# A change to a kernel

A Trainium2 kernel in raw Bass. Each change is traced through the code before it is run; then its result is given, and at the end why.

## The inputs

From the reference program:

~~~python
D_MODEL = 1024
BATCH = 1
SEQ = 512
DEPTH = 2
CHUNK = 64
N_A_LAYERS = DEPTH // 2
N_B_LAYERS = DEPTH - N_A_LAYERS
A_HEADS = 8
A_HEAD_K = 128
A_HEAD_V = 128
A_QK_WIDTH = A_HEADS * A_HEAD_K
A_V_WIDTH = A_HEADS * A_HEAD_V
A_CONV = 4
A_CONV_WIDTH = 2 * A_QK_WIDTH + A_V_WIDTH
A_IN_WIDTH = 2 * A_QK_WIDTH + 2 * A_V_WIDTH + 2 * A_HEADS
B_HEADS = 16
B_HEAD_DIM = 64
B_WIDTH = B_HEADS * B_HEAD_DIM
LEFT_CHUNKS = 8
BAND = (LEFT_CHUNKS + 1) * CHUNK
REL_CLIP = 256
FFN_DIM = 2816
FFN_CONV = 3
EPS = 1e-6
NEG_INF = -1e30
DEPTH_2 = 1
N_HEADS_SB = 8
HEAD_DIM_SB = 64
D_SB = N_HEADS_SB * HEAD_DIM_SB
N_GROUPS_SGU = 8
GROUP_DIM_SGU = 64
D_SGU = N_GROUPS_SGU * GROUP_DIM_SGU
SGU_CHUNK = 128
Q_BLOCK = 128
IN_WIDTHS = (D_SB, D_SB, D_SB, D_SB, D_SGU, D_SGU, D_SGU, D_MODEL, D_MODEL)
D_IN = 4 * D_SB + 3 * D_SGU + 2 * D_MODEL
_drawn_inputs = setup_inputs
def setup_inputs(seed=0):
    out = dict(first_inputs(seed))
    for name, value in second_inputs(seed + 1).items():
        if name != "x":
            out[name + "_2"] = value
    return out
def setup_inputs(seed=0):
    import zlib
    import numpy as np
    out = dict(_drawn_inputs(seed))
    spreads = {}
    factors = {'a_out_norm': 4.032,
     'kv_norm': 8.0,
     'b_norm': 8.0,
     'b_rel_bias': 5.647,
     'f_norm': 2.693,
     'f_conv_b': 5.509,
     'sgu_ln_g_2': 3.434,
     'sgu_ln_b_2': 3.077,
     'b_spatial_2': 2.938}
    for name, (base, spread) in spreads.items():
        noise = np.random.default_rng([zlib.crc32(name.encode()), seed]).standard_normal(out[name].shape)
        drawn = base * np.exp(spread * noise) if base else spread * noise
        out[name] = __import__('jax').numpy.asarray(drawn.astype(out[name].dtype))
    for name, factor in factors.items():
        out[name] = (out[name] * factor).astype(out[name].dtype)
    return out
~~~

## The kernel

This version passes the check below. Parts that the changes do not touch are left out, as marked.

~~~python
from contextlib import ExitStack
import concourse.bass as bass
from concourse import mybir
F32 = mybir.dt.float32
F32R = mybir.dt.float32r
ALU = mybir.AluOpType
ACT = mybir.ActivationFunctionType
AX_X = mybir.AxisListType.X
P = 128
S = 512
D = 1024
KD = D // P
# ... lines 13 to 17 left out
PAIRS = 8
SBP = 4
# ... lines 20 to 40 left out
FROM_ONE_DVE = ("gy_ready", "mg_lo_ready", "mg_ready", "mixed_read", "ob_lo_ready", "sk_o_ready")
# ... lines 42 to 46 left out
def at(steps, name):
    return steps.index(name) + 1
# ... lines 49 to 64 left out
        which = 0 if kc == 8 else 1
# ... lines 66 to 72 left out
def build(nc, xT, w8, w11, w_gates, consts, vecs, a_log, dt_bias, rel_flip, ln_gb, w_spat, b_spat, outT,
          last_stage="out"):
    st = plan()
    stages = ORDER[:ORDER.index(last_stage) + 1]
    ctx = ExitStack()
    with ctx:
# ... lines 79 to 101 left out
        def ev(name):
            if name not in made:
                made[name] = ctx.enter_context(nc.semaphore(name))
            return made[name]
# ... lines 106 to 175 left out
        ext = r.sb("ext", [2 * PAIRS, EXT])
        relf = r.sb("relf", [2 * PAIRS, 513])
# ... lines 178 to 181 left out
        ob_hi = r.sb("ob_hi", [P, PAIRS, S], F32R)
        ob_lo = r.sb("ob_lo", [P, PAIRS, S], F32R)
# ... lines 184 to 193 left out
        at_vs = r.sb("at_vs", [P, NC, 2, 2, 64], F32R)
        at_o = r.sb("at_o", [P, S])
# ... lines 196 to 230 left out
        acc = ctx.enter_context(nc.psum_tensor("acc", [P, 3, S], F32))
# ... lines 232 to 234 left out
        pd = ctx.enter_context(nc.psum_tensor("pd", [P, S], F32))
        ext_dram = nc.dram_tensor("ext_dram", [2 * PAIRS, EXT], F32, kind="Internal").ap()
        bias_dram = nc.dram_tensor("bias_dram", [2 * PAIRS, P, S], F32, kind="Internal").ap()
# ... lines 238 to 243 left out
        acc_done, acc_free = ev("acc_done"), ev("acc_free")
# ... lines 245 to 250 left out
        for name, after in zip(stages, stages[1:]):
# ... lines 252 to 255 left out
        def bank(s, j):
            if s is st["stick_z"] and j >= 2:
                return [acc[:, 2, :], pa[:, 0, :]][j - 2]
            return acc[:, j % s.slots, :]
# ... lines 260 to 263 left out
        def chunks(ap):
            return ap.rearrange("p (t q) -> p t q", t=NC)
# ... lines 266 to 281 left out
        def _(sp):
            def load_x(n):
                part = slice(X_PARTS[n], X_PARTS[n + 1])
# ... lines 285 to 288 left out
            for name in stages:
# ... lines 290 to 314 left out
                if name == "attn":
# ... lines 316 to 318 left out
                    def double_k(i, e):
                        if (i, e) > (0, 0):
                            sp.wait_ge(ev("k_doubled"), 16 * (2 * i + e))
                        sp.wait_ge(ev("kq_lo_ready"), 4 * i + 2 * e + 1)
                        own, other = slice(64 * e, 64 * e + 64), slice(64 - 64 * e, P - 64 * e)
                        sp.dma_start(at_ks[other, e, :, :].bitcast(F32), at_ks[own, e, :, :].bitcast(F32)).then_inc(ev("k_doubled"), 16)
# ... lines 325 to 333 left out
                    for i in range(PAIRS - 1):
                        if i + 3 < PAIRS:
                            load_tile(i + 3, 0)
                        if i == PAIRS - 2 and "b_out" in stages:
# ... lines 338 to 341 left out
                        if i + 3 < PAIRS:
# ... lines 343 to 346 left out
                if name == "b_out":
                    sp.wait_ge(ev("ob_lo_ready"), PAIRS + 1)
# ... lines 349 to 360 left out
        def _(pool):
# ... lines 362 to 378 left out
            pool.dma_start(bias_dram, bass.AP(ext_dram.tensor, P - 1, [[EXT, 2 * PAIRS], [-1, P], [1, S]])
# ... lines 380 to 382 left out
            pool.dma_start(bias_dram[:, 0:64, S - 64:S].rearrange("h p x -> p h x"),
                           negs[:].unsqueeze(1).to_broadcast([64, 2 * PAIRS, 64])).then_inc(ev("bias_table"), 16)
# ... lines 385 to 388 left out
            if "attn" in stages:
                pool.wait_ge(ev("bias_table"), 48)
                pool.wait_ge(acc_free, st["attn"].first)
                for n in range(2 * PAIRS):
# ... lines 393 to 397 left out
            if "stick" in stages:
                pool.wait_ge(acc_free, st["stick_z"].first)
                moved = ((slice(0, LAST), slice(0, LAST)), (slice(LAST, LAST + 1), slice(P - 1, P)), (slice(LAST + 1, P), slice(LAST, P - 1)))
                for to, of in moved:
                    pool.dma_start(order[to, 0:3, :], consts[of, C_SUF:C_NEGD + 1:2, :]).then_inc(ev("tables_landed"), 16)
                for e in range(2):
                    other = slice(64 - 64 * e, P - 64 * e)
# ... lines 405 to 431 left out
        def _(pe):
# ... lines 433 to 469 left out
            def norm(n):
                pe.wait_ge(ev("ssq_added"), KD * (n + 1))
                mm(pd[:], ones, ssq[:], start=True, stop=True).then_inc(ev("norm_sum"), 1)
# ... lines 473 to 477 left out
            for n in range(WAKING):
                mm(pd[:], rr[:, 0, :], rr[:].rearrange("p t q -> p (t q)"), start=True, stop=True)
            s = st["delta"]
            for k in range(KD + 3):
                if k < KD:
# ... lines 483 to 485 left out
                    mm(acc[:, 2, :], wg_hi[:, k, :], xhi[:, k, :], start=(k == 0), stop=False)
                    mm(acc[:, 2, :], wg_hi[:, k, :], xlo[:, k, :], start=False, stop=False)
                    m = mm(acc[:, 2, :], wg_lo[:, k, :], xhi[:, k, :], start=False, stop=(k == KD - 1))
# ... lines 489 to 542 left out
            def levels(i, last):
# ... lines 544 to 546 left out
                for n in range(NL):
# ... lines 548 to 565 left out
                    for t in range(NC):
# ... lines 567 to 570 left out
                        else:
                            m = mm(pd[0:64, t * 64:t * 64 + 64], xm[:, t, 0:64], tt[:, t, 64:P], start=True, stop=True)
# ... lines 573 to 578 left out
            def delta(i, last, last_qkv=False):
# ... lines 580 to 591 left out
                for t in range(NC):
                    q = slice(t * P, t * P + P)
                    if t > 0:
                        pe.wait_ge(ev("state_ready"), i * (NC - 1) + t)
                        mm(pb[:, q], kn[:, q], state[:], start=True, stop=True).then_inc(ev("ks_done"), 1)
                        mm(acc[:, 2, q], state[:], qe[:, q], start=True, stop=False)
# ... lines 598 to 608 left out
                    if t < NC - 1:
                        mm(pd[:, q], kend[:, t, :], vn[:, t, :], start=True, stop=True).then_inc(ev("s_done"), 1)
                    m = mm(acc[:, 2, q], vn[:, t, :], gd[:, t, 1, :], start=(t == 0), stop=True)
# ... lines 612 to 620 left out
                mm(pd[:], ones, sq_o[:], start=True, stop=True).then_inc(ev("o_sums"), 1)
# ... lines 622 to 650 left out
            def ffn(layer, m, n):
# ... lines 652 to 657 left out
                    for j in range(s.n):
                        tile(s, i, j)
                s = st[f"down{layer}"]
                pe.wait_ge(acc_free, s.first - 1)
                with pe.Fori(0, s.bodies) as i:
                    for j in range(s.n):
                        pe.wait_ge(w_lo_ready, s.number(i, j) + 1)
                        if j < 2:
                            pe.wait_ge(ev("hid_lo_ready"), KF * layer + KH * (j + 1))
                        if j % 2 == 0:
                            pe.wait_ge(acc_free, s.number(i, j) - 2)
                        product(s, j, acc[:, j // 2, :], hid_hi, hid_lo, 0, KH, x_at=(j % 2) * KH,
                                first=0 if j % 2 == 0 else -1, last=KH - 1 if j % 2 else -1
                                ).then_inc(acc_done, 1)
            def pieces(s, i, done, upto, last_x=(xhi, xlo)):
                while done < upto:
                    j, k0 = done // KD, done % KD
                    k1 = min(KD, k0 + upto - done)
                    tile(s, i, j, *(last_x if j == 2 else (xhi, xlo)), k0=k0, k1=k1)
                    done += k1 - k0
            def attention(n):
                s = st["attn"]
                units = 8 * PAIRS
                opening(s, 2, 0)
                norm(n)
                pe.wait_ge(acc_free, s.first)
                opening(s, 3, 1, a=xq_hi, b=xq_lo)
                tile(s, 0, 2)
                def dense(done, upto):
                    while done < upto:
# ... lines 688 to 694 stand in the diff
                    o = st["b_out"]
                    for c in range(done, upto):
                        j, k = (c // (KD - 2), c % (KD - 2)) if c < 2 * (KD - 2) else (c - 2 * (KD - 2), KD - 2)
                        pe.wait_ge(ev("ob_lo_ready"), k + 2)
                        tile(o, 0, j, ob_hi, ob_lo, k0=k, k1=k + 1)
                whole, lead = 3 * KD * (PAIRS - 1), 3
                def fill(step, half):
                    done, upto = [min(whole, 3 * n + lead) for n in (step, step + 1)]
                    cut = min(whole, done + 2)
                    if done < whole:
                        dense(*((cut, upto) if half else (done, cut)))
                    elif half:
                        first = -(-(whole - lead) // 3)
                        next_dense(*((n - first) * 14 // (units + 3 - first) for n in (step, step + 1)))
                def turn_v(i):
                    pe.wait_ge(acc_free, s.number(i, 2) + 1)
                    for t in range(NC):
                        m = turn(acc[:, 2, t * P:t * P + P], at_v[:, t * P:t * P + P], ident)
                    m.then_inc(ev("at_v_turned"), 1)
                def scores(u):
                    i, e, b = u // 8, u % 8 // 4, u % 4
                    if b == 0:
                        pe.wait_ge(ev("kq_lo_ready"), 4 * i + 2 * e + 2)
                        pe.wait_ge(ev("k_doubled"), 16 * (2 * i + e + 1))
                    if u >= 2:
                        pe.wait_ge(ev("biased"), u - 1)
                    out, q = pa[:, u % 2, 0:(b + 1) * P], at_qs[:, e, b * P:b * P + P]
                    mm(out, q, at_ks[:, e, 0, 0:(b + 1) * P], start=True, stop=False)
                    mm(out, q, at_ks[:, e, 1, 0:(b + 1) * P], start=False, stop=True).then_inc(ev("scores_done"), 1)
                dense(0, lead)
                turn_v(0)
                scores(0)
                for step in range(units + 3):
                    if step + 1 < units:
                        scores(step + 1)
                    fill(step, 0)
                    if 2 <= step < units + 2:
                        u, b = step - 2, (step - 2) % 4
                        pe.wait_ge(ev("prob_ready"), u + 1)
                        if u >= 2:
                            pe.wait_ge(ev("pt_lo_ready"), u - 1)
                        for k in range(b + 1):
                            m = turn([pb, pc][u % 2][:, k * P:k * P + P], prob[:, u % 3, k * P:k * P + P], ident)
                        m.then_inc(ev("prob_turned"), 1)
                    fill(step, 1)
# ... lines 740 to 746 stand in the diff
                            v = at_vs[:, k, n % 2, :, :].rearrange("p a d -> p (a d)")
                            p = slice(4 * k, 3 * k + 4)
                            mm(pd[:, k * P:S], v, pt_hi[:, p, :].rearrange("p b q -> p (b q)"), start=(k == 0), stop=False)
                            m = mm(pd[:, k * P:S], v, pt_lo[:, p, :].rearrange("p b q -> p (b q)"), start=False, stop=(k == 3))
                        m.then_inc(ev("pv_done"), 1)
                    if step % 8 == 0 and 0 < step < units:
                        turn_v(step // 8)
            def stick():
                s = st["stick"]
                units = 8 * SBP
                pieces(s, 0, 0, 3 * KD)
                pe.wait_ge(ev("heads_zeroed"), 7)
                def dense(done, upto):
                    while done < upto:
                        i, j, k0 = 1 + done // (3 * KD), done % (3 * KD) // KD, done % KD
                        k1 = min(KD, k0 + upto - done)
                        if j == 1 and k0 == 0:
                            pe.wait_ge(ev("sk_vt_ready"), i)
                        if i < SBP:
                            tile(s, i, j, k0=k0, k1=k1)
                        else:
                            tile(st["sgu"], 0, j, k0=k0, k1=k1)
                        done += k1 - k0
                def upto(step):
                    whole = 3 * KD * (SBP - 1)
                    if 3 * (step + 2) <= whole:
                        return 3 * (step + 2)
                    first = whole // 3 - 2
                    return whole + (step - first) * 3 * KD // (units + 3 - first)
                def turn_v(i):
                    pe.wait_ge(acc_free, s.number(i, 1) + 1)
                    for t in range(NC):
                        m = turn(acc[:, 1, t * P:t * P + P], sk_v[:, t * P:t * P + P], ident)
# ... lines 780 to 783 left out
                for step in range(units + 4):
                    if step < units:
# ... lines 786 to 795 left out
                    if step >= 4:
# ... lines 797 to 802 left out
                        for c0, c1 in zip(cuts, cuts[1:]):
                            m = mm(pd[:, c0 * P:c1 * P], sk_vt[:, e, i % 2, k, :],
# ... lines 805 to 810 left out
                    if 2 <= step < units + 2:
# ... lines 812 to 818 left out
                    if step % 8 == 6 and step < units - 8:
# ... lines 820 to 844 left out
            def merge():
                s = st["merge"]
                def both_up(i, start=False):
                    pe.wait_ge(w_lo_ready, s.number(i, 2) + 1)
                    pe.wait_ge(acc_free, s.number(i, 2) - 2)
                    product(s, 2, acc[:, 2, :], ya_hi, ya_lo, 0, 4, last=3)
# ... lines 851 to 871 left out
            if "b_out" in stages:
                pe.wait_ge(ev("ob_lo_ready"), PAIRS + 1)
# ... lines 874 to 905 left out
        def _(act):
            A = nc.scalar.activation
            tables = nc.scalar.preload_act_table_set
            def cast(s, i, j):
                act.wait_ge(raw_landed[j], i * 16 + 16 * (s.landed[j] + 1))
                A(split(s, j, 0), raw(s, j), ACT.Copy).then_inc(w_hi_ready, 1)
# ... lines 912 to 924 left out
            def split_x(m, gain, hi, k):
                A(hi[:, k, :], h[:, k, :], ACT.Copy, scale=gain[:, k, :]).then_inc(ev("x_hi_ready"), 1)
# ... lines 927 to 935 left out
            def root(n):
                act.wait_ge(ev("norm_sum"), n + 1)
                A(rstd[:], pd[:], ACT.Ln, bias=eps_d, scale=1.0 / D).then_inc(ev("norm_ln"), 1)
# ... lines 939 to 945 left out
            for n, name in enumerate(FROM_ONE_ACT):
                A(begun[:, 8 + n:9 + n], eps_d, ACT.Copy).then_inc(ev(name), 1)
            s = st["delta"]
            act.wait_ge(ev("gains_landed"), 16)
            for k in range(KD):
                if k in X_PARTS:
                    act.wait_ge(ev(f"x_landed{X_PARTS.index(k)}"), 16)
# ... lines 953 to 956 left out
                if k == 0:
                    act.wait_ge(ev("wg_landed"), 16)
                    act.wait_ge(ev("zeroed"), 2)
                    A(wg_hi[:, :, 0:16], wg[:], ACT.Copy).then_inc(ev("wg_hi_ready"), 1)
# ... lines 961 to 968 left out
            def conv_newest(j, head, i):
                w = vec[:, V_ACONV + 32 * (j - 1):V_ACONV + 32 * j].rearrange("p (h t) -> p h t", t=4)
                act.wait_ge(acc_free, s.number(i, j) + 1)
                A(ys[:, j - 1, :], tmp[:, j % 2, :], ACT.Copy, scale=w[:, head, 3:4]).then_inc(ev("conv_newest"), 1)
            def silu(i, j):
# ... lines 974 to 978 left out
                A(kq[:, :, 1, :] if j == 1 else ys[:, j - 1, :], chunks(ys[:, 0, :]) if j == 1 else ys[:, j - 1, :], ACT.Silu
# ... lines 980 to 983 left out
            def square_q(i):
# ... lines 985 to 987 left out
                A(chunks(sq[:, 0, :]), kq[:, :, 1, :], ACT.Square, scale=EPS ** 0.5 * P).then_inc(ev("q_squared"), 1)
# ... lines 989 to 1018 left out
            def kend_of(i):
                act.wait_ge(ev("k_turned"), i + 1)
                for t in range(NC):
                    x = A(kend[:, t, :], pb[:, t * P:t * P + P], ACT.Copy, scale=kes[:, i, t:t + 1])
                x.then_inc(ev("kend_ready"), 1)
            def bv_of(i):
                act.wait_ge(ev("v_turned"), i + 1)
                for t in range(NC):
                    x = A(bv[:, t, :], pc[:, t * P:t * P + P], ACT.Copy, scale=beta[:, i, t:t + 1])
# ... lines 1028 to 1031 left out
            def delta(i, last, last_qkv=False):
# ... lines 1033 to 1051 left out
                def vn_of(t):
                    act.wait_ge(ev("v_done"), i * NC + (t + 1))
                    A(vn[:, t, :], pc[:, t * P:t * P + P], ACT.Copy).then_inc(ev("vn_ready"), 1)
# ... lines 1055 to 1068 left out
                A(sq_o[:], acc[:, 2, :], ACT.Square).then_inc(ev("o_squared"), 1)
                A(osb[:], acc[:, 2, :], ACT.Copy)
# ... lines 1071 to 1073 left out
                A(ro[:], pd[:], ACT.Ln, bias=eps_q, scale=1.0 / P).then_inc(ev("o_ln"), 1)
# ... lines 1075 to 1081 left out
                A(o_hi[:, i, :], oy[:], ACT.Copy).then_inc(ev("o_hi_ready"), 1)
# ... lines 1083 to 1120 left out
                                    act.wait_ge(ev("ssq2_added"), i * per + m)
                                A(tmp_more[:, 0, :], h[:, i * per + m, :], ACT.Square, scale=gains(G_FIN)[:, i * per + m, :]
                                  ).then_inc(ev("hg_squared"), 1)
                        if end:
                            cast_ahead(s, i, j, last)
                each(act, s.bodies, body)
            def ffn(layer, n, after, gain):
                s = st[f"up{layer}"]
                w = vec[:, V_FCONV + 132 * layer:V_FCONV + 132 * layer + 132].rearrange("p (g f t) -> p g f t", g=2, t=3)
                wb = vec[:, V_FBIAS + 44 * layer:V_FBIAS + 44 * layer + 44].rearrange("p (g f a) -> p g f a", g=2, a=1)
                tables("silu_and_others")
                def body(i, last):
                    for j in range(4):
                        f, g = i * 2 + j // 2, j % 2
                        cast_ahead(s, i, j, last)
                        act.wait_ge(acc_free, s.number(i, j) + 1)
                        A(fy[:, j, :], tmp[:, j % 2, :], ACT.Identity, scale=w[:, g, f, 2:3], bias=wb[:, g, f, :]
                          ).then_inc(ev("ffn_newest"), 1)
                        if g == 1:
                            act.wait_ge(ev("ffn_conv"), i * 4 + (2 * KF * layer + j))
                            A(fy[:, j - 1, :], fy[:, j - 1, :], ACT.Silu).then_inc(ev("gate_silu"), 1)
                            act.wait_ge(ev("hid_ready"), f + (KF * layer + 1))
                            A(hid_hi[:, f, :], fy[:, j, :], ACT.Copy).then_inc(ev("hid_hi_ready"), 1)
                each(act, s.bodies, body)
                residual(f"down{layer}", n, after, gain)
            def attention():
                s = st["attn"]
                units = 8 * PAIRS
                def head_hi(i, e, j):
                    own = slice(64 * e, 64 * e + 64)
                    act.wait_ge(acc_free, s.number(i, j) + 1)
# ... lines 1152 to 1164 stand in the diff
                head_hi(0, 0, 1)
# ... lines 1166 to 1182 stand in the diff
                        A(prob[:, u % 3, 0:w], prob[:, u % 3, 0:w], ACT.Exp, bias=nmax[:, u % 8:u % 8 + 1], scale=-1.0,
                          accum_out=psum_[:, u % 8:u % 8 + 1]).then_inc(ev("prob_exp"), 1)
                    if 1 <= step < units + 1:
                        u, w = step - 1, ((step - 1) % 4 + 1) * P
                        act.wait_ge(ev("prob_rsum"), u + 1)
                        A(prob[:, u % 3, 0:w], prob[:, u % 3, 0:w], ACT.Copy, scale=psum_[:, u % 8:u % 8 + 1]).then_inc(ev("prob_ready"), 1)
                    if 2 <= step < units + 2:
                        u, b = step - 2, (step - 2) % 4
                        act.wait_ge(ev("prob_turned"), u + 1)
# ... lines 1192 to 1204 stand in the diff
                        if r in (2, 5, 7) and i < PAIRS - 2:
                            cast_ahead(s, i + 1, (2, 5, 7).index(r), False)
                    if step == units - 12:
                        act.wait_ge(acc_done, s.number(PAIRS - 1, 0) + 1)
# ... lines 1209 to 1215 stand in the diff
            def stick():
                s = st["stick"]
                tables("natural_log_exp_and_others")
                for j in range(3):
                    cast_ahead(s, 0, j, False)
                act.wait_ge(ev("heads_zeroed"), 4)
                units = 8 * SBP
                def turned_v(i):
                    act.wait_ge(ev("sk_v_turned"), i + 1)
                    for e in range(2):
                        x = A(sk_vt[:, e, i % 2, :, 64 * e:64 * e + 64], chunks(acc[:, 1, :])[:, :, 64 * e:64 * e + 64], ACT.Copy)
                    x.then_inc(ev("sk_vt_ready"), 1)
                turned_v(0)
                for step in range(units + 5):
                    i, v = step // 8, step % 8
                    if step < units:
                        u, e, k = step, step % 2, 3 - step % 8 // 2
                        g = slice(SEG[k], SEG[k] + (4 - k) * P)
                        act.wait_ge(ev("logits_done"), u + 1)
                        A(zs[:, e, g], pa[:, u % 2, 0:(4 - k) * P], ACT.Copy).then_inc(ev("zs_ready"), 1)
                    if 1 <= step < units + 1:
                        u, e, k = step - 1, (step - 1) % 2, 3 - (step - 1) % 8 // 2
                        g = slice(SEG[k], SEG[k] + (4 - k) * P)
                        act.wait_ge(ev("z_abs"), u + 1)
                        A(sw[:, e, g], sw[:, e, g], ACT.Exp, scale=-1.0).then_inc(ev("z_exp"), 1)
                        act.wait_ge(ev("z_exp"), u + 1)
                        A(sw[:, e, g], sw[:, e, g], ACT.Ln, bias=1.0).then_inc(ev("z_ln"), 1)
                    if 3 <= step < units + 3:
                        u, e, k = step - 3, (step - 3) % 2, 3 - (step - 3) % 8 // 2
                        g = slice(SEG[k], SEG[k] + (4 - k) * P)
                        act.wait_ge(ev("dmasked"), u + 1)
                        A(sw[:, e, g], zs[:, e, g], ACT.Exp).then_inc(ev("sw_ready"), 1)
                    if i < SBP - 1 and v in (2, 5, 7):
                        if v == 7:
                            turned_v(i + 1)
                        cast_ahead(s, i + 1, (2, 5, 7).index(v), i + 1 == SBP - 1)
                    if step >= 12 and v == 4:
                        n = step // 8 - 1
                        act.wait_ge(ev("sk_o_ready"), n + 2)
                        A(ya_hi[:, n, :], sk_o[:], ACT.Copy).then_inc(ev("ya_hi_ready"), 1)
            def gating():
                s = st["sgu"]
                def body(i, last):
# ... lines 1259 to 1275 left out
                    A(yb_hi[:, i, :], gy[:], ACT.Copy).then_inc(ev("yb_hi_ready"), 1)
                each(act, GPP, body)
            def merge():
                s = st["merge"]
                tables("sigmoid_and_others")
                def body(i, last):
# ... lines 1282 to 1293 left out
                    A(mg_hi[:, i, :], mg[:, 0, :], ACT.Copy).then_inc(ev("mg_hi_ready"), 1)
# ... lines 1295 to 1315 left out
            if "stick" in stages:
                act.wait_ge(ev("norm_sum"), n + 1)
                A(rstd1, pd[:], ACT.Ln, bias=eps_d, scale=1.0 / D).then_inc(ev("norm_ln"), 1)
# ... lines 1319 to 1347 left out
        def _(dve):
# ... lines 1349 to 1351 left out
            def low(s, i, j):
                dve.wait_ge(w_hi_ready, s.number(i, j) + 1)
                tt_(split(s, j, 1), raw(s, j), split(s, j, 0).bitcast(F32), ALU.subtract).then_inc(w_lo_ready, 1)
            def low_ahead(s, i, j, last):
                if j + s.slots < s.n:
                    low(s, i, j + s.slots)
                elif not last:
                    low(s, i + 1, j + s.slots - s.n)
                elif s.follow:
                    low(s.follow, 0, j + s.slots - s.n)
# ... lines 1362 to 1365 left out
            def split_x(m, gain, hi, lo, k):
                dve.wait_ge(ev("x_hi_ready"), k + (KD * m + 1))
                stt(lo[:, k, :], h[:, k, :], gain[:, k, :], hi[:, k, :].bitcast(F32), ALU.mult, ALU.subtract
# ... lines 1369 to 1379 left out
            for k in range(KD):
                split_x(0, gains(G_A), xhi, xlo, k)
                if k == 0:
                    dve.wait_ge(ev("wg_hi_ready"), 1)
                    dve.wait_ge(ev("zeroed"), 3)
                    tt_(wg_lo[:, :, 0:16], wg[:], wg_hi[:, :, 0:16].bitcast(F32), ALU.subtract).then_inc(ev("wg_lo_ready"), 1)
# ... lines 1386 to 1394 left out
            def take(i, j):
                dve.wait_ge(acc_done, s.number(i, j) + 1)
                out = ys[:, 3, :] if j == 0 else tmp[:, j % 2, :]
                tt_(out, acc[:, j % 2, :], rstd[:], ALU.mult).then_inc(acc_free, 1)
# ... lines 1399 to 1410 left out
            tt_(sq[0:16, 0, :], acc[0:16, 2, :], rstd[0:16, :], ALU.mult).then_inc(ev("gate_dve"), 1)
            take(-1, 1)
# ... lines 1413 to 1435 left out
            tt_(flat(kes), pb[:, 32:64], flat(cc), ALU.subtract).then_inc(ev("gate_dve"), 1)
            conv_older(-1, 1, 0, (3,))
            take(-1, 2)
# ... lines 1439 to 1445 left out
            nc.vector.tensor_copy(ext[:, 0:255], relf[:, 0:1].to_broadcast([2 * PAIRS, 255])).then_inc(ev("ext_ready"), 1)
            nc.vector.tensor_copy(ext[:, 255:EXT], relf[:, 0:EXT - 255]).then_inc(ev("ext_ready"), 1)
            take(-1, 3)
            conv_older(-1, 3, 0)
            NL = len(LEVELS)
            def unit_qk(i):
# ... lines 1452 to 1455 left out
                tt_(kq[:, :, 0, :], chunks(kn[:]), chunks(brow[:]), ALU.mult).then_inc(ev("kb_ready"), 1)
            def exponent(i):
                dve.wait_ge(ev("rows_landed"), i * 32 + 32)
                for t in range(NC):
                    x = ts_(dec[:, t, :], crow[:, t * P:t * P + P], cc[:, i, t:t + 1], 0.0, ALU.subtract, ALU.min)
# ... lines 1461 to 1486 left out
            def decayed_q(i):
                dve.wait_ge(ev("qkv_silu"), i * 3 + 1)
                dve.wait_ge(ev("ecrow_ready"), i + 1)
                tt_(chunks(qe[:]), kq[:, :, 1, :], chunks(ecrow[:]), ALU.mult).then_inc(ev("qe_ready"), 1)
            def delta(i, last, last_qkv=False):
                def between(gap):
# ... lines 1493 to 1496 left out
                    if gap == 0:
                        take(i, 1)
# ... lines 1499 to 1502 left out
                    if gap == 5:
                        take(i, 2)
# ... lines 1505 to 1508 left out
                    if gap == 10:
                        take(i, 3)
                for n in range(NL):
                    dve.wait_ge(ev("x_done"), i * NL + (n + 1))
                    if n < NL - 2:
                        tt_(xm[:], chunks(pb[:]), over_chunks(cst[:, C_LEV + n, :]), ALU.mult).then_inc(ev("xm_ready"), 1)
# ... lines 1515 to 1523 left out
                    if n < NL - 2:
                        tt_(tn[:], tn[:], chunks(pc[:]), ALU.add).then_inc(ev("tn_ready"), 1)
# ... lines 1526 to 1532 left out
                    else:
                        x = pd[0:64, 0:4 * 64].rearrange("p (t c) -> p t c", t=NC)
# ... lines 1535 to 1538 left out
                for t in range(NC):
                    q = slice(t * P, t * P + P)
# ... lines 1541 to 1549 left out
                    if t < NC - 1:
                        dve.wait_ge(ev("s_done"), i * (NC - 1) + (t + 1))
                        if t == 0:
                            nc.vector.tensor_copy(state[:], pd[:, q]).then_inc(ev("state_ready"), 1)
                        else:
                            dve.wait_ge(ev("state_ready"), i * (NC - 1) + t)
                            stt(state[:], state[:], ecl[:, i, t:t + 1], pd[:, q], ALU.mult, ALU.add
# ... lines 1557 to 1569 left out
                if not last:
                    decayed_q(i + 1)
                    dve.wait_ge(ev("oy_ready"), i + 1)
                    take(i + 1, 0)
                dve.wait_ge(ev("bias_table"), 48)
                dve.wait_ge(ev("o_hi_ready"), i + 1)
                tt_(o_lo[:, i, :], oy[:], o_hi[:, i, :].bitcast(F32), ALU.subtract).then_inc(ev("o_lo_ready"), 1)
# ... lines 1577 to 1581 left out
            take(0, 0)
# ... lines 1583 to 1589 left out
            def residual(name, n, m_x=None, gain=None):
# ... lines 1591 to 1596 left out
                def body(i, last):
                    for j in range(s.n):
                        m = j if s.kc == KD else j // 2
                        if s.kc == KD or j % 2:
                            dve.wait_ge(acc_done, s.number(i, j) + 1)
                            tt_(h[:, i * per + m, :], h[:, i * per + m, :], acc[:, m % 2, :], ALU.add
                                ).then_inc(acc_free, 1 if s.kc == KD else 2)
                        end = last and j == s.n - 1
                        if not end:
                            low_ahead(s, i, j, last)
# ... lines 1607 to 1617 left out
                        if end:
                            low_ahead(s, i, j, last)
                each(dve, s.bodies, body)
            def ffn(layer, n, m_x, gain):
# ... lines 1622 to 1624 left out
                def body(i, last):
                    for j in range(4):
                        f, g = i * 2 + j // 2, j % 2
                        dve.wait_ge(acc_done, s.number(i, j) + 1)
                        tt_(tmp[:, j % 2, :], acc[:, j % 2, :], rstd[:], ALU.mult).then_inc(acc_free, 1)
                        low_ahead(s, i, j, last)
                        dve.wait_ge(ev("ffn_newest"), i * 4 + (2 * KF * layer + j + 1))
                        stt(fy[:, j, 1:S], tmp[:, j % 2, 0:S - 1], w[:, g, f, 1:2], fy[:, j, 1:S], ALU.mult, ALU.add
                            ).then_inc(ev("ffn_tap"), 1)
                        dve.wait_ge(ev("ffn_tap"), i * 4 + (2 * KF * layer + j + 1))
                        stt(fy[:, j, 2:S], tmp[:, j % 2, 0:S - 2], w[:, g, f, 0:1], fy[:, j, 2:S], ALU.mult, ALU.add
                            ).then_inc(ev("ffn_conv"), 1)
                        if g == 1:
                            dve.wait_ge(ev("gate_silu"), f + (KF * layer + 1))
                            dve.wait_ge(ev("ffn_conv"), i * 4 + (2 * KF * layer + j + 1))
                            tt_(fy[:, j, :], fy[:, j, :], fy[:, j - 1, :], ALU.mult).then_inc(ev("hid_ready"), 1)
                            dve.wait_ge(ev("hid_hi_ready"), f + (KF * layer + 1))
                            tt_(hid_lo[:, f, :], fy[:, j, :], hid_hi[:, f, :].bitcast(F32), ALU.subtract
                                ).then_inc(ev("hid_lo_ready"), 1)
                each(dve, s.bodies, body)
                residual(f"down{layer}", n, m_x, gain)
            def attention(n):
                s = st["attn"]
                units = 8 * PAIRS
                def take(i, j):
                    dve.wait_ge(acc_done, s.number(i, j) + 1)
                    if j == 1:
                        stt(at_q, acc[:, 1, :], 0.125, rstd[:], ALU.mult, ALU.mult).then_inc(acc_free, 1)
                    else:
                        tt_([at_k, None, at_v[:]][j], acc[:, j, :], rstd[:], ALU.mult).then_inc(acc_free, 1)
                def head_lo(i, e, j):
                    own, other = slice(64 * e, 64 * e + 64), slice(64 - 64 * e, P - 64 * e)
                    dve.wait_ge(acc_free, s.number(i, j) + 1)
# ... lines 1658 to 1667 stand in the diff
                head_lo(0, 0, 0)
                take(0, 1)
                low_ahead(s, 0, 1, False)
                head_lo(0, 0, 1)
                head_lo(0, 1, 0)
# ... lines 1673 to 1681 stand in the diff
                        if u % 4 == 0:
                            dve.wait_ge(ev("bias_landed"), 16 * (u // 4 + 1))
                        dve.wait_ge(ev("scores_done"), u + 1)
                        if u >= 3:
                            dve.wait_ge(ev("prob_turned"), u - 2)
                        nc.vector.tensor_tensor_reduce(prob[:, u % 3, 0:w], pa[:, u % 2, 0:w], bias[:, e, S - w:S], -1.0, TOP,
                                                       ALU.add, ALU.min, nmax[:, u % 8:u % 8 + 1]).then_inc(ev("biased"), 1)
                    if 1 <= step < units + 1:
                        u = step - 1
                        dve.wait_ge(ev("prob_exp"), u + 1)
                        nc.vector.reciprocal(psum_[:, u % 8:u % 8 + 1], psum_[:, u % 8:u % 8 + 1]).then_inc(ev("prob_rsum"), 1)
                    if 3 <= step < units + 3:
                        u, b = step - 3, (step - 3) % 4
# ... lines 1695 to 1726 stand in the diff
            def stick():
                s = st["stick"]
                def take(i, j):
                    dve.wait_ge(acc_done, s.number(i, j) + 1)
                    if j < 2:
                        out = chunks([sk_k[:, i % 2, :], sk_v[:]][j])
                        y, f = chunks(acc[:, j, :]), chunks(rstd[:])
                        tt_(out[:, :, 0:LAST], y[:, :, 0:LAST], f[:, :, 0:LAST], ALU.mult)
                        tt_(out[:, :, LAST:LAST + 1], y[:, :, P - 1:P], f[:, :, P - 1:P], ALU.mult)
                        tt_(out[:, :, LAST + 1:P], y[:, :, LAST:P - 1], f[:, :, LAST:P - 1], ALU.mult).then_inc(acc_free, 1)
                    else:
                        for e in range(2):
                            own = slice(64 * e, 64 * e + 64)
                            x = stt(sk_q[own, i % 2, e, :], acc[own, 2, :], 0.125, rstd[own, :], ALU.mult, ALU.mult)
                        x.then_inc(acc_free, 1)
                for j in range(3):
                    if j == 2:
                        dve.wait_ge(ev("heads_zeroed"), 7)
                    take(0, j)
                    low_ahead(s, 0, j, False)
                units = 8 * SBP
                for step in range(units + 5):
                    i, v = step // 8, step % 8
                    ahead = i < SBP - 1
                    if ahead and v == 7:
                        take(i + 1, 2)
                    if step < units:
                        u, e, k = step, step % 2, 3 - step % 8 // 2
                        g = slice(SEG[k], SEG[k] + (4 - k) * P)
                        dve.wait_ge(ev("zs_ready"), u + 1)
                        stt(sw[:, e, g], zs[:, e, g], -1.0, zs[:, e, g], ALU.mult, ALU.max).then_inc(ev("z_abs"), 1)
                    if 3 <= step < units + 3:
                        u, e, k = step - 3, (step - 3) % 2, 3 - (step - 3) % 8 // 2
                        g = slice(SEG[k], SEG[k] + (4 - k) * P)
                        dve.wait_ge(ev("suffix_done"), u + 1)
                        tt_(zs[:, e, g], zs[:, e, g], [pb, pc][u % 2][:, 0:(4 - k) * P], ALU.subtract
# ... lines 1763 to 1766 left out
                    if 1 <= step < units + 1:
                        u, e, k = step - 1, (step - 1) % 2, 3 - (step - 1) % 8 // 2
                        g = slice(SEG[k], SEG[k] + (4 - k) * P)
# ... lines 1770 to 1773 left out
                        if k < 3:
                            later = slice(SEG[k] + P, SEG[k] + (4 - k) * P)
# ... lines 1776 to 1778 left out
                    if ahead and v in (2, 5):
                        take(i + 1, v // 3)
                    if ahead and v in (3, 6):
                        low_ahead(s, i + 1, v // 3 - 1, i + 1 == SBP - 1)
                    if 0 < i < SBP and v == 0:
                        low_ahead(s, i, 2, i == SBP - 1)
                    if step >= 11 and v == 3:
                        n = step // 8 - 1
                        dve.wait_ge(ev("sk_o_done"), n + 1)
                        tt_(sk_o[:], pd[:], sk_z[:, n, :], ALU.mult).then_inc(ev("sk_o_ready"), 1)
                    if step >= 12 and v == 4:
                        n = step // 8 - 1
                        dve.wait_ge(ev("ya_hi_ready"), n + 1)
                        tt_(ya_lo[:, n, :], sk_o[:], ya_hi[:, n, :].bitcast(F32), ALU.subtract).then_inc(ev("ya_lo_ready"), 1)
            def gating():
                s = st["sgu"]
                def body(i, last):
                    for j in range(3):
                        dve.wait_ge(acc_done, s.number(i, j) + 1)
                        tt_([gv, gu, gz][j][:], acc[:, j, :], rstd[:], ALU.mult).then_inc(acc_free, 1)
                    for j in range(3):
                        low_ahead(s, i, j, last)
# ... lines 1801 to 1807 left out
                    tt_(xc[:], turned, mu[:].unsqueeze(2).to_broadcast(g8), ALU.subtract).then_inc(ev("vnorm_step"), 1)
# ... lines 1809 to 1825 left out
                    tt_(chunks(gy[:]), chunks(pc[:]), over_chunks(bsp[:, i, :]), ALU.add).then_inc(ev("mixed_read"), 1)
# ... lines 1827 to 1830 left out
                    tt_(yb_lo[:, i, :], gy[:], yb_hi[:, i, :].bitcast(F32), ALU.subtract).then_inc(ev("yb_lo_ready"), 1)
                each(dve, GPP, body)
            def merge():
                s = st["merge"]
                def body(i, last):
                    for j in range(2):
                        dve.wait_ge(acc_done, s.number(i, j) + 1)
                        tt_(ga[:, j, :], acc[:, j, :], rstd[:], ALU.mult).then_inc(acc_free, 1)
                        low_ahead(s, i, j, last)
# ... lines 1840 to 1843 left out
                    tt_(mg[:, 0, :], acc[:, 2, :], ga[:, 0, :], ALU.mult).then_inc(acc_free, 1)
# ... lines 1845 to 1849 left out
                    else:
                        low_ahead(s, i, 2, last)
                    dve.wait_ge(ev("mg_hi_ready"), i + 2)
                    dve.wait_ge(ev("mg_ready"), i + 2)
                    tt_(mg_lo[:, i, :], mg[:, 0, :], mg_hi[:, i, :].bitcast(F32), ALU.subtract).then_inc(ev("mg_lo_ready"), 1)
# ... lines 1855 to 1872 left out
            if "stick" in stages:
# ... lines 1874 to 1882 left out
                for j in range(4):
# ... lines 1884 to 1887 left out
                    if j < 2:
                        low_ahead(s, 0, j, True)
# ... lines 1890 to 1923 left out
def kernel(**inputs):
# ... lines 1925 to 1940 left out
    order.append(stack([kv[:PAIRS], kv[PAIRS:], q], 1).reshape(3 * PAIRS, P, KD, P))
# ... lines 1942 to 1985 left out
~~~

## The check

Each version is built for the chip and then run in the instruction-level simulator with its race detector on. The run must end, and the outputs must be finite and agree with the reference within bounds. A version can fail by a data race, a semaphore race, a deadlock, NaN or inf, wrong values, a read of memory that it has not written, or a refusal by the build. The simulator fills memory that was never written with NaN and refuses most reads of bytes that still belong to an earlier tile.

## Change 1, to the kernel above

~~~diff
--- before.py
+++ after.py
@@ -688,7 +688,7 @@
                         i, j, k0 = 1 + done // (3 * KD), done % (3 * KD) // KD, done % KD
                         k1 = min(KD, k0 + upto - done)
                         if j == 2 and k0 == 0:
-                            pe.wait_ge(ev("vt_lo_ready"), 2 * i)
+                            pe.wait_ge(ev("vt_lo_ready"), i)
                         tile(s, i, j, *((xq_hi, xq_lo) if j == 1 else (xhi, xlo)), k0=k0, k1=k1)
                         done += k1 - k0
                 def next_dense(done, upto):
@@ -740,7 +740,7 @@
                     if step >= 6 and step % 4 == 2:
                         n = (step - 6) // 4
                         pe.wait_ge(ev("pt_lo_ready"), 4 * n + 4)
-                        pe.wait_ge(ev("vt_lo_ready"), n + 1)
+                        pe.wait_ge(ev("vt_lo_ready"), n // 2 + 1)
                         if n > 0:
                             pe.wait_ge(ev("at_o_steps"), 2 * n)
                         for k in range(NC):
@@ -1152,13 +1152,11 @@
                     if i > 0:
                         act.wait_ge(ev("scores_done"), 8 * i + 4 * e - 4)
                     A([at_ks[own, e, 0, :], at_qs[own, e, :]][j], [at_k, at_q][j][own, :], ACT.Copy).then_inc(ev("kq_hi_ready"), 1)
-                def turned_v(i, e):
+                def turned_v(i):
                     act.wait_ge(ev("at_v_turned"), i + 1)
-                    if e > 0:
-                        act.wait_ge(ev("vt_lo_ready"), 2 * i + 1)
                     if i > 0:
-                        act.wait_ge(ev("pv_done"), 2 * i + e - 1)
-                    A(at_vs[:, :, e, 0, :], chunks(acc[:, 2, :])[:, :, 64 * e:64 * e + 64], ACT.Copy).then_inc(ev("vt_hi_ready"), 1)
+                        act.wait_ge(ev("pv_done"), 2 * i)
+                    A(at_vs[:, :, :, 0, :], chunks(acc[:, 2, :]).rearrange("p t (e d) -> p t e d", e=2), ACT.Copy).then_inc(ev("vt_hi_ready"), 1)
                 cast_ahead(s, 0, 0, False)
                 head_hi(0, 0, 0)
                 cast_ahead(s, 0, 1, False)
@@ -1166,17 +1164,9 @@
                 head_hi(0, 1, 0)
                 head_hi(0, 1, 1)
                 cast_ahead(s, 0, 2, False)
-                turned_v(0, 0)
-                turned_v(0, 1)
-                for step in range(units + 5):
+                turned_v(0)
+                for step in range(units + 6):
                     i, r = step // 8, step % 8
-                    if 7 <= step < units + 4 and step % 4 == 3:
-                        n = (step - 7) // 4
-                        own = slice(64 * (n % 2), 64 * (n % 2) + 64)
-                        act.wait_ge(ev("pv_done"), n + 1)
-                        if n >= 2:
-                            act.wait_ge(ev("ob_lo_ready"), n // 2 + 1)
-                        A(at_o[own, :], pd[64:P, :], ACT.Copy).then_inc(ev("at_o_steps"), 1)
                     if step < units:
                         u, w = step, (step % 4 + 1) * P
                         act.wait_ge(ev("biased"), u + 1)
@@ -1192,13 +1182,18 @@
                         if b == 0 and u > 0:
                             act.wait_ge(ev("pv_done"), u // 4)
                         A(turned(pt_hi, b), chunks([pb, pc][u % 2][:])[:, 0:b + 1, :], ACT.Copy).then_inc(ev("pt_hi_ready"), 1)
+                    if 7 <= step < units + 4 and step % 4 == 3:
+                        n = (step - 7) // 4
+                        own = slice(64 * (n % 2), 64 * (n % 2) + 64)
+                        act.wait_ge(ev("pv_done"), n + 1)
+                        if n >= 2:
+                            act.wait_ge(ev("ob_lo_ready"), n // 2 + 1)
+                        A(at_o[own, :], pd[64:P, :], ACT.Copy).then_inc(ev("at_o_steps"), 1)
                     if 0 < i < PAIRS:
                         if r in (0, 1):
                             head_hi(i, 1, r)
-                        if r == 1:
-                            turned_v(i, 0)
-                        if r == 3:
-                            turned_v(i, 1)
+                        if r == 2:
+                            turned_v(i)
                     if i < PAIRS - 1:
                         if r in (4, 5):
                             head_hi(i + 1, 0, r - 4)
@@ -1209,7 +1204,7 @@
                         cast(st["b_out"], 0, 0)
                     if step == units - 9:
                         open_stage("b_out", (1,))
-                    if step >= 11 and r == 3:
+                    if step >= 12 and r == 4:
                         n = step // 8 - 1
                         act.wait_ge(ev("at_o_steps"), 4 * n + 4)
                         A(ob_hi[:, n, :], at_o[:], ACT.Copy).then_inc(ev("ob_hi_ready"), 1)
@@ -1658,10 +1653,10 @@
                     dve.wait_ge(ev("kq_hi_ready"), 4 * i + 2 * e + j + 1)
                     hi, lo = [(at_ks[own, e, 0, :], at_ks[own, e, 1, :]), (at_qs[own, e, :], at_qs[other, e, :])][j]
                     tt_(lo, [at_k, at_q][j][own, :], hi.bitcast(F32), ALU.subtract).then_inc(ev("kq_lo_ready"), 1)
-                def turned_v(i, e):
-                    dve.wait_ge(ev("vt_hi_ready"), 2 * i + e + 1)
-                    tt_(at_vs[:, :, e, 1, :], chunks(acc[:, 2, :])[:, :, 64 * e:64 * e + 64], at_vs[:, :, e, 0, :].bitcast(F32),
-                        ALU.subtract).then_inc(ev("vt_lo_ready"), 1)
+                def turned_v(i):
+                    dve.wait_ge(ev("vt_hi_ready"), i + 1)
+                    tt_(at_vs[:, :, :, 1, :], chunks(acc[:, 2, :]).rearrange("p t (e d) -> p t e d", e=2),
+                        at_vs[:, :, :, 0, :].bitcast(F32), ALU.subtract).then_inc(ev("vt_lo_ready"), 1)
                 dve.wait_ge(ev("rstd_ready"), n)
                 take(0, 0)
                 low_ahead(s, 0, 0, False)
@@ -1673,9 +1668,8 @@
                 head_lo(0, 1, 1)
                 take(0, 2)
                 low_ahead(s, 0, 2, False)
-                turned_v(0, 0)
-                turned_v(0, 1)
-                for step in range(units + 5):
+                turned_v(0)
+                for step in range(units + 6):
                     i, r = step // 8, step % 8
                     if step < units:
                         u, e, w = step, step % 8 // 4, (step % 4 + 1) * P
@@ -1695,32 +1689,32 @@
                         dve.wait_ge(ev("pt_hi_ready"), u + 1)
                         tt_(turned(pt_lo, b), chunks([pb, pc][u % 2][:])[:, 0:b + 1, :], turned(pt_hi, b).bitcast(F32), ALU.subtract
                             ).then_inc(ev("pt_lo_ready"), 1)
-                    if 7 <= step < units + 4 and step % 4 == 3:
-                        n = (step - 7) // 4
+                    if i < PAIRS - 1:
+                        if r in (2, 5, 7):
+                            j = (2, 5, 7).index(r)
+                            dve.wait_ge(ev("kq_lo_ready"), 4 * i + 3 + min(j, 1))
+                            take(i + 1, j)
+                        if r in (5, 6):
+                            head_lo(i + 1, 0, r - 5)
+                        if r in (3, 6) and i < PAIRS - 2:
+                            low_ahead(s, i + 1, r // 3 - 1, False)
+                    if 0 < i < PAIRS:
+                        if r in (1, 2):
+                            head_lo(i, 1, r - 1)
+                        if r == 3:
+                            turned_v(i)
+                        if r == 0 and i < PAIRS - 1:
+                            low_ahead(s, i, 2, False)
+                    if 8 <= step < units + 5 and step % 4 == 0:
+                        n = (step - 8) // 4
                         own = slice(64 * (n % 2), 64 * (n % 2) + 64)
                         dve.wait_ge(ev("at_o_steps"), 2 * n + 1)
                         tt_(at_o[own, :], pd[0:64, :], at_o[own, :], ALU.add).then_inc(ev("at_o_steps"), 1)
-                    if 0 < i < PAIRS:
-                        if r in (0, 1):
-                            head_lo(i, 1, r)
-                        if r == 1:
-                            turned_v(i, 0)
-                        if r == 3:
-                            turned_v(i, 1)
-                        if r == 0 and i < PAIRS - 1:
-                            low_ahead(s, i, 2, False)
-                    if i < PAIRS - 1:
-                        if r in (2, 5, 7):
-                            take(i + 1, (2, 5, 7).index(r))
-                        if r in (4, 5):
-                            head_lo(i + 1, 0, r - 4)
-                        if r in (3, 6) and i < PAIRS - 2:
-                            low_ahead(s, i + 1, r // 3 - 1, False)
                     if step == units - 11:
                         low(st["b_out"], 0, 0)
                     if step == units - 8:
                         open_stage("b_out", (1,))
-                    if step >= 12 and r == 4:
+                    if step >= 13 and r == 5:
                         n = step // 8 - 1
                         dve.wait_ge(ev("ob_hi_ready"), n + 1)
                         tt_(ob_lo[:, n, :], at_o[:], ob_hi[:, n, :].bitcast(F32), ALU.subtract).then_inc(ev("ob_lo_ready"), 1)
~~~

### Trace

1. The diff, in order.
 - PE: the guard before `tile(s, i, 2)` becomes `vt_lo_ready >= i`. The guard before the PV product becomes `n // 2 + 1`.
 - ACT `turned_v(i)`: one copy from acc bank 2 into `at_vs[:, :, :, 0, :]`, waiting on `pv_done 2 * i`. It is called once at start and then at r == 2. The loop grows to `units + 6`.
 - ACT: the `at_o` copy moves behind the `pt_hi` block. The `ob_hi` copy moves from r == 3 to r == 4.
 - DVE `turned_v(i)`: one subtract, at r == 3. The `at_o` add moves to step % 4 == 0. `head_lo` moves one step later. `take` gains a `kq_lo_ready` wait. `ob_lo` moves to r == 5.

2. Shapes. `at_vs` is [P, 4, 2, 2, 64], so `[:, :, :, 0, :]` is [P, 4, 2, 64] with steps 256, 128, 1. The source is 512 contiguous fp32 of acc bank 2, viewed as [P, 4, 2, 64]. Each has three free dims, within the three 3-D patterns the Trainium skill gives for a tensor-tensor instruction. The DVE subtract takes one PSUM and one SBUF input. Head e gets columns 64e to 64e+63, as the two earlier calls did, and PE still reads `at_vs[:, k, n % 2, :, :]` as hi then lo. The operands are legal and the mapping is unchanged.

3. Counts of `vt_hi_ready` and `vt_lo_ready`. Each now rises once per pair, so pair i ends at i+1. DVE waits `vt_hi_ready i + 1`. PV n belongs to pair n // 2: n=0 and 1 wait for 1, n=2 for 2, n=15 for 8. The dense tile (i, 2) overwrites acc bank 2 after pair i-1 was split, count i: i=1 waits 1, i=7 waits 7. All printed users are converted.

4. Can `at_vs` be overwritten while PE reads it? Pair i-1's last PV is n = 2i-1, which brings `pv_done` to 2i, and ACT waits exactly that. DVE writes the lo half after `vt_hi_ready`, so it inherits the order. The dropped `vt_lo_ready 2 * i + 1` wait kept ACT's second read of bank 2 away from DVE's first; now ACT reads once and DVE reads after its increment. PE's next write to the bank waits for the DVE count. No bank overlap remains.

5. Does the late turn of V block anything? For i=1: PE issues `turn_v(1)` at the end of step 8, after `take(1, 2)` at DVE step 7. PE's PV n=1 is at step 10, waiting `at_o_steps 2`, which the DVE add for n=0 at step 8 meets. ACT step 10 runs `turned_v(1)` with `pv_done 2`. DVE step 11 runs it. PE needs count 2 at step 12: `fill(12, 0)` has done=39, cut=41, crossing tile index 40, which is (2, 2), k0=0. DVE step 11 needs `scores_done 12`, issued in PE step 10, `prob_turned 9`, PE step 10, and `pt_hi_ready 9`, ACT step 10. None lies behind PE step 12. The same offsets hold for i=6. For i=7, PV n=14 at step 62 needs DVE step 59.

6. The `at_o` chain. PV n at PE step 4n+6; ACT copy at 4n+7; DVE add at 4n+8; PV n+1 at 4n+10 waits `at_o_steps 2n + 2`. ACT's copy n+1 waits `pv_done n + 2`, which follows that wait, so ACT and DVE increments alternate. ACT reads pd[64:128] and DVE pd[0:64] only after ACT's increment.

7. Could the copy of the next pair hit `at_o` before `ob_lo` reads it? For n=2 ACT at step 15 waits `ob_lo_ready 2`. The semaphore starts at one by `FROM_ONE_DVE`, so 2 means pair 0 is finished, at DVE step 13. `ob_hi` for pair 0 is at ACT step 12, waiting `at_o_steps 4`, met by the add for n=1 at DVE step 12. That DVE step needs exp of u=11, ACT step 11, and `pt_hi` of u=9, ACT step 11. It never needs anything behind ACT's wait. Closed, and without a cycle.

8. Last trips. Both loops run steps 0 to 69. The last PV is at 66, copy at 67 (< 68), add at 68 (< 69), `ob_hi` n=7 at 68, `ob_lo` n=7 at 69. All eight pairs are written, reaching `ob_lo_ready 9`, the PAIRS + 1 that `b_out` waits for.

9. `next_dense`: `first` is 55. c=5 (k=5) falls in step 60, and `ob_lo` of pair 5 is at DVE step 53. c=12 and 13 (k=6) fall in step 66, against DVE step 61. The one-step delay fits.

10. `take` now precedes `head_lo` in a step. Can `take(i+1, 0)` at r == 2 destroy `at_k` before `head_lo(i, 1, 0)` and `head_hi(i, 1, 0)` read it? It waits `kq_lo_ready 4i + 3`, the count after `head_lo(i, 1, 0)` at r == 1, itself behind the ACT read. `take(i+1, 1)` at r == 5 waits 4i+4, after `head_lo(i, 1, 1)` at r == 2. These waits name earlier DVE instructions, so they cannot hang. `take(i+1, 2)` rewrites `at_v` only after `acc_done` of a tile PE issues behind `turn_v(i)`.

11. Head order. `head_lo` increments run (i,1,0), (i,1,1), (i+1,0,0), (i+1,0,1), matching 4i+2e+j+1. Scores 8i+4 is issued at PE step 8i+3 and needs 4i+4 from DVE step 8i+2. Scores 8i+8 is issued at step 8i+7 and needs 4i+6 from step 8i+6, where ACT supplied hi at 8i+5 after `take(i+1, 1)`. That take needs dense index 24i+16, inside PE step 8i+4. Each is available one step ahead.

12. The K doubling on SP waits on the same counts. The SP load order between doublings is partly left out; the one swap in DVE order is `low_ahead(s, i, 2)` now ahead of `head_lo(i, 1, 0)`. No printed line makes a cycle.

13. Weighing: no fault follows from the printed lines. The riskiest new access is the whole-pair ACT write of `at_vs`, closed by `act.wait_ge(ev("pv_done"), 2 * i)`; next is `take` over `at_k`, closed by the new `kq_lo_ready` wait. The remaining risk is an unprinted user of the rescaled counts or the SP order. The forecast is that the version passes.

Verdict before the run: it passes the check (chance of passing: 91 in 100).

### Result

The version passed the check. It also gave the right result on a Trainium2 chip.

## Why change 1 passed

A near version failed with a data race:

~~~text
RaceCondition: Single-core race (core 0)
WRITE(tmp_59) without proper synchronization with prior op READ(tmp_59) which is DVE instruction #866, but this WRITE is only synchronized with DVE instructions through #864.
Prior Instruction I-8983 : DVE TensorTensor wait:S[kq_hi_ready]>=7 out=[dt.float32r@at_ks_116_set+132608:[[2048, 64], [1, 512]]] in=[dt.float32@tmp_59_set+65536:[[1024, 64], [1, 512]], dt.float32@at_ks_116_set+132096:[[2048, 64], [1, 512]]] op=AluOpType.subtract  update:S[kq_lo_ready]++1
[cut]
~~~

From that version to this one:

~~~diff
--- before.py
+++ after.py
@@ -1692,5 +1692,7 @@
                     if i < PAIRS - 1:
                         if r in (2, 5, 7):
-                            take(i + 1, (2, 5, 7).index(r))
+                            j = (2, 5, 7).index(r)
+                            dve.wait_ge(ev("kq_lo_ready"), 4 * i + 3 + min(j, 1))
+                            take(i + 1, j)
                         if r in (5, 6):
                             head_lo(i + 1, 0, r - 5)
~~~

The easiest place to break is the rewrite of `at_k` for the next pair. `head_lo(i, 1, 0)` now runs at r == 1 and reads `at_k`; `take(i + 1, 0)` overwrites it at r == 2. Both are DVE instructions, and the Trainium skill says the DRAIN does not make a same-engine read-after-write safe; the message applies the like demand to a write after a read.

The near version's message fits this pair. `kq_hi_ready` >= 7 is 4i + 2e + j + 1 at i = 1, e = 1, j = 0: `head_lo(1, 1, 0)` at step 9, DVE instruction #866. The write is `take(2, 0)` at step 10, the next DVE write of `at_k`, ordered only through #864. At step 10, `prob_exp` 10 proves the `biased` reduction that opened step 9, and `pt_hi_ready` 8 proves, through ACT's wait on `prob_rsum` 9, the reciprocal after it; both are ahead of that read.

This version adds `dve.wait_ge(ev("kq_lo_ready"), 4 * i + 3 + min(j, 1))`: 7 for `take(2, 0)`, exactly the count #866's own increment reaches. For j = 1 and 2 it waits 8, reached by `head_lo(1, 1, 1)` at step 10. Each awaited increment is issued earlier on DVE, so no cycle arises.

Before the change `head_lo(i, 1, 0)` ran at r == 0, so the same `prob_exp` wait at r == 2 likely covered it.

The trace in hindsight. The forecast was right. Step 10 decided it: it asked whether `take(i+1, 0)` could destroy `at_k` and closed it with the new wait. Step 12 is false in "the one swap in DVE order": `take(i + 1, 0)` now also precedes `head_lo(i, 1, 1)`, and `take(i + 1, 1)` now precedes `head_lo(i + 1, 0, 0)`. Step 11 is false in "needs dense index 24i+16": the last piece of tile (i+1, 1) is index 24i+15, still inside PE step 8i+4. Step 12 rested partly on SP lines left out; the pass settles that doubt and the one about unprinted users of the rescaled counts.

To carry over. When DVE instructions are moved between steps of a software pipeline, check each overwrite of a shared buffer against the last earlier DVE read of it, and find a wait whose count includes that read; a wait that proves only an instruction issued before the read does not cover it.
